# A change to a kernel

A Trainium2 kernel in Tile for eight cores. Each change is traced through the code before it is run; then its result is given, and at the end why.

## The inputs

From the reference program:

~~~python
D_MODEL = 2048
BATCH = 1
SEQ = 256
DEPTH = 1
D_MIX = D_MODEL
RET_HEADS = 8
RET_DK = 128
RET_DV = 128
RET_QK_WIDTH = RET_HEADS * RET_DK
RET_WIDTH = RET_HEADS * RET_DV
RET_CHUNK = 128
SWA_HEADS = 16
SWA_KV_HEADS = 2
SWA_HEAD_DIM = 64
SWA_WIDTH = SWA_HEADS * SWA_HEAD_DIM
SWA_KV_WIDTH = SWA_KV_HEADS * SWA_HEAD_DIM
WINDOW = 128
MEM_LEN = 256
XA_HEADS = 4
XA_HEAD_DIM = D_MODEL // XA_HEADS
D_FF = 5632
ROPE_THETA = 10000.0
EPS = 1e-6
IN_SIZES = [RET_QK_WIDTH, RET_QK_WIDTH, RET_WIDTH, RET_WIDTH, SWA_WIDTH, SWA_KV_WIDTH, SWA_KV_WIDTH]
IN_COLS = sum(IN_SIZES)
IN_SPLITS = [int(v) for v in np.cumsum(IN_SIZES)[:-1]]
kernel_name = "hymba_retention_swa_macaron_block"
_drawn_inputs = setup_float32
def setup_float32(seed: int = 0) -> dict:
    key = jax.random.key(0)
    ks = jax.random.split(key, 24)
    f32 = jnp.float32
    L, D = DEPTH, D_MODEL
    def w(k, shape, fan_in):
        return jax.random.normal(k, shape, f32) * (fan_in ** -0.5)
    def gain(k, shape):
        return 1.0 + 0.02 * jax.random.normal(k, shape, f32)
    return {
        "x": jax.random.normal(ks[0], (BATCH, SEQ, D), f32),
        "mem": jax.random.normal(ks[1], (BATCH, MEM_LEN, D), f32),
        "ffn1_norm": gain(ks[2], (L, D)),
        "ffn1_w_gate": w(ks[3], (L, D, D_FF), D),
        "ffn1_w_up": w(ks[4], (L, D, D_FF), D),
        "ffn1_w_down": w(ks[5], (L, D_FF, D), D_FF),
        "mix_norm": gain(ks[6], (L, D)),
        "w_in": w(ks[7], (L, D, IN_COLS), D),
        "ret_gn_gain": gain(ks[8], (L, RET_WIDTH)),
        "swa_sinks": 0.5 * jax.random.normal(ks[9], (L, SWA_HEADS), f32),
        "w_out": w(ks[10], (L, D_MIX, D), D_MIX),
        "xa_norm": gain(ks[11], (L, D)),
        "mem_norm": gain(ks[12], (L, D)),
        "xa_wq": w(ks[13], (L, D, D), D),
        "xa_wkv": w(ks[14], (L, D, 2 * D), D),
        "xa_wo": w(ks[15], (L, D, D), D),
        "ffn2_norm": gain(ks[16], (L, D)),
        "ffn2_w_gate": w(ks[17], (L, D, D_FF), D),
        "ffn2_w_up": w(ks[18], (L, D, D_FF), D),
        "ffn2_w_down": w(ks[19], (L, D_FF, D), D_FF),
        "final_norm": gain(ks[20], (D,)),
    }
def setup_float32(seed=0):
    import zlib
    import numpy as np
    out = dict(_drawn_inputs(seed))
    spreads = {}
    factors = {'ffn1_norm': 5.414,
     'mix_norm': 3.41,
     'ret_gn_gain': 7.801,
     'swa_sinks': 62.656,
     'xa_norm': 8.0,
     'mem_norm': 8.0,
     'ffn2_norm': 7.964,
     'final_norm': 8.242}
    for name, (base, spread) in spreads.items():
        noise = np.random.default_rng([zlib.crc32(name.encode()), seed]).standard_normal(out[name].shape)
        drawn = base * np.exp(spread * noise) if base else spread * noise
        out[name] = __import__('jax').numpy.asarray(drawn.astype(out[name].dtype))
    for name, factor in factors.items():
        out[name] = (out[name] * factor).astype(out[name].dtype)
    return out
def setup_inputs():
    return {k: jnp.asarray(v).astype(jnp.bfloat16) for k, v in setup_float32(0).items()}
~~~

## The kernel

This version passes the check below. Parts that the changes do not touch are left out, as marked.

~~~python
import numpy as np
import ml_dtypes
from concourse import mybir
import concourse.bass as bass
from concourse.expressions import smin
from concourse.replica_groups import get_cc_xor_peer_info
G8 = [list(range(8))]
G2 = [[0, 1], [2, 3], [4, 5], [6, 7]]
BF = mybir.dt.bfloat16
F16 = mybir.dt.float16
F32 = mybir.dt.float32
U16 = mybir.dt.uint16
AF = mybir.ActivationFunctionType
ALU = mybir.AluOpType
AX = mybir.AxisListType
ET = mybir.EngineType
EPS = 1e-6
DUMP = None
def input_shard_spec():
    A = ("core_a", "core_b", "hbm")
    return {
        "ffn1_w_gate": (None, None, A),
# ... lines 23 to 37 left out
def make_tables():
    d = np.arange(128)
    pos = np.arange(256, dtype=np.float32)
    def rope_tab(dim):
# ... lines 42 to 46 left out
        return np.tile(cc, (128 // dim, 1)), np.tile(ss, (128 // dim, 1))
# ... lines 48 to 80 left out
def kernel(tc, ins, outs):
# ... lines 82 to 89 left out
    def dump(name, ap):
        if DUMP is not None:
            DUMP(name, ap)
    SYNC = mybir.DependencyInfo(mybir.DependencyClass.Sync, mybir.DependencyReason.DATA)
    clk = dict(pe=0.0, dve=0.0, act=0.0, pool=0.0, dma=0.0)
# ... lines 95 to 97 left out
    LAT = dict(pe=0.2, dve=0.13, act=0.13, pool=0.15)
    def ready(x):
        return rdy.get(x.tensor.name, 0.0)
    def account(e, outs_, ins_, cost):
        t = max([clk[e]] + [ready(x) for x in ins_]) + cost
        clk[e] = t
        for o in outs_:
            rdy[o.tensor.name] = t + LAT[e]
    class Eng:
        def __init__(self, name, eng):
            self.name, self.eng = name, eng
# ... lines 109 to 125 left out
    V, S, P = Eng("dve", nc.vector), Eng("act", nc.scalar), Eng("pool", nc.gpsimd)
    def mm(o, lhsT, rhs, start=True, stop=True):
        account("pe", [o], [lhsT, rhs], o.free_size() * (0.00052 if lhsT.dtype != F32 else 0.0021))
        pe_last[0] = nc.tensor.matmul(o, lhsT, rhs, start=start, stop=stop)
    def tr(o, src, eye):
        account("pe", [o], [src], o.free_size() * (0.00052 if src.dtype != F32 else 0.0021))
        pe_last[0] = nc.tensor.transpose(o, src, eye)
    def exchanged(stream, moves):
        sig = max(clk["pool"], arrived.get(stream, 0.0))
        clk["pool"] = sig + 0.2
        for ds, ss, us in moves:
            t = max([clk["pool"], sig + 1.2] + [ready(x) for x in ss])
            clk["pool"] = t + 0.1
            end = max(clk["dma"], t + 0.4) + us
            clk["dma"] = max(clk["dma"], clk["pe"]) + us
            for d in ds:
                rdy[d.tensor.name] = end + 0.9
            arrived[stream] = end + 0.7
# ... lines 144 to 149 left out
    ):
        def ps(dt=F32, n=512, name="ps"):
            return pp.tile([128, n], dt, name=name, tag="ps")
        def at(shape, dt, name, tag=None, bufs=None):
            return ap.tile(list(shape), dt, name=name, tag=tag or name, bufs=bufs)
        def big(name, shape, dt):
            return at(shape, dt, name, "big8", 3)
        def s4(name, shape, dt):
            return at(shape, dt, name, "s4", 7)
        def hg4(name):
            return at((128, 16, 128), F16, name, "hg4", 4)
        def two(name, shape, dt):
            return at(shape, dt, name, "two", 2)
        def one(name, shape=(128, 256), dt=F32):
            return at(shape, dt, name, "one", 6)
        def half(name, shape=(128, 128), dt=F32):
            return at(shape, dt, name, "half", 12)
        def qtr(name, shape=(128, 128), dt=F16):
            return at(shape, dt, name, "qtr", 6)
        def col(name, n=2):
            return at((128, n), F32, name, "col", 32)
        xtok = big("xtok", [128, 2, 2048], BF)
        xv = ins["x"][0].rearrange("(t p) n -> p t n", p=128)
# ... lines 173 to 186 left out
        CROW = (0, 128, 320, 448, 576, 256)
        GOFF = (0, 128, 768, 896, 1024)
        UOFF = (1152, 1280, 384, 512, 640)
        SEGS = (("gate", 0, 320, 0), ("up", 256, 448, 320), ("gate", 320, 384, 768), ("up", 0, 256, 1152))
        def gu_tile(n):
            return [wp.tile([128, 4, 1408], BF, name=f"{n}_w{q}", tag="wgu", bufs=4) for q in range(4)]
        def gu_load(W, n, k0, kn, seg):
            nm, lo, wd, dst = SEGS[seg]
            v = ins[f"{n}_w_{nm}"][0].rearrange("(k p) n -> p k n", p=128)
            kk = k0 % 4
            return nc.sync.dma_start(out=W[k0 // 4][:, kk : kk + kn, dst : dst + wd], in_=v[:, k0 : k0 + kn, lo : lo + wd])
        def w8(name, shape=(128, 16, 256)):
            return wp.tile(list(shape), BF, name=name, tag="w8", bufs=7)
# ... lines 200 to 213 left out
        loads = []
        late = {}
        avail = {}
        def later(us, f):
            loads.append((us, f))
        win = [None] * 3
# ... lines 220 to 226 left out
        def ld_win(s, kc):
            if kc == 0:
                win[s] = w8(f"win{s}")
            late[f"win{s}{kc}"] = True
            return nc.sync.dma_start(out=win[s][:, 8 * kc : 8 * kc + 8], in_=wiv[:, 8 * kc : 8 * kc + 8, bass.ds(segoff[s], 256)])
# ... lines 232 to 242 left out
        later(0.4, lambda: nc.sync.dma_start(out=mask[:], in_=mask_d[:]))
        def ld(key, f):
            def go():
                late[key], ins_ = f()
                return ins_
            return go
        def ld_mtok():
            t = big("mtok", [128, 2, 2048], BF)
            return t, nc.sync.dma_start(out=t[:], in_=ins["mem"][0].rearrange("(t p) n -> p t n", p=128))
        def ld_wkv(i):
            t = w8(f"wkv{i}")
            return t, nc.sync.dma_start(out=t[:], in_=ins["xa_wkv"][0].rearrange("(k p) n -> p k n", p=128)[:, :, bass.ds(pid * 256 + 2048 * i, 256)])
        def ld_wout():
            t = w8("wout")
            return t, nc.sync.dma_start(out=t[:], in_=ins["w_out"][0].rearrange("(k p) n -> p k n", p=128))
        def ld_wq():
            t = w8("wq", (128, 8, 512))
            return t, nc.sync.dma_start(out=t[:], in_=ins["xa_wq"][0].rearrange("(k p) n -> p k n", p=128))
        wov = ins["xa_wo"][0].rearrange("(k p) (s m c) -> p k s m c", p=128, s=8, m=2)
        def ld_wo(k):
            late[f"wo{k}"] = True
            if k == 0:
                late["wo"] = w8("wo", (128, 4, 1024))
            return nc.sync.dma_start(out=late["wo"][:, k].rearrange("p (s c) -> p s c", s=8), in_=wov[:, k, :, bass.ds(mm_, 1), :].rearrange("p s m c -> p s (m c)"))
        def ld_gu2(q, sg):
            late[f"gu{q}{sg}"] = True
            if q == 0 and sg == 0:
                late["f2W"] = gu_tile("f2")
            return gu_load(late["f2W"], "ffn2", 4 * q, 4, sg)
        def ld_dn2(c):
            late[f"dn{c}"] = True
            if c % 2 == 0:
                late[f"f2d{c // 2}"] = w8(f"f2d{c // 2}", (128, 2, 8, 256))
            t = late[f"f2d{c // 2}"]
            v = ins["ffn2_w_down"][0].rearrange("(r x) n -> x r n", x=704)
            if c < 5:
                return nc.sync.dma_start(out=t[:, c % 2], in_=v[CROW[c] : CROW[c] + 128])
            return nc.sync.dma_start(out=t[0:64, 1], in_=v[256:320])
        def gu2(qs, sgs=range(4)):
            for q in qs:
                for sg in sgs:
                    later(1.2, lambda q=q, sg=sg: ld_gu2(q, sg))
        later(3.2, ld("wk", lambda: ld_wkv(0)))
        gu2((0, 1))
        later(3.2, ld("wv", lambda: ld_wkv(1)))
        later(3.2, ld("wq", ld_wq))
        later(3.2, ld("wout", ld_wout))
        for k in range(4):
            later(1.6, lambda k=k: ld_wo(k))
        gu2((2, 3))
        for c in range(6):
            later(1.6, lambda c=c: ld_dn2(c))
        def pump(force=None):
            while loads and clk["dma"] < clk["pe"] + 2.0:
                us, f = loads.pop(0)
                before = set(late)
                i = f()
                tc.add_manual_dep(i.ins, pe_last[0].ins.name, SYNC, reason="pace")
                clk["dma"] = max(clk["dma"], clk["pe"]) + us
                for key in set(late) - before:
                    avail[key] = clk["dma"] + 2.2
# ... lines 304 to 324 left out
        def diag(c, name):
            dg = half(name + "_dg")
            V.tensor_scalar(dg[:], eye32[:], c, None, ALU.mult)
            return dg
        def spread(cols, name):
            pb = ps()
            for i, c in enumerate(cols):
                mm(pb[:, i * 128 : i * 128 + 128], ones32[:], diag(c, name)[:])
            return pb
# ... lines 334 to 369 left out
        def x_spread(T):
            r, s = rx[T]
            pb = spread([r[:], s[:]], "x")
            rhox[T] = half("rhox")
            V.tensor_copy(rhox[T][:], pb[:, 0:128])
            sx[T] = at([128, 128], F32, f"sx{T}")
            V.tensor_copy(sx[T][:], pb[:, 128:256])
            px = ps(BF, 1024)
            for b in range(2):
                tr(px[:, b * 128 : b * 128 + 128], h0[T][:, b * 128 : b * 128 + 128], eyeb[:])
            h = at([128, 2, 128], F32, "h0", "hs", 4)
            V.tensor_copy(h[:].rearrange("p b t -> p (b t)"), px[:, 0:256])
            h0[T] = h
        GROUPS = ((0, 1), (2, 3), (4, 5))
        def ffn_mm(pt, W, hg, gi, k):
            Wk = W[k // 4][:, k % 4]
            st, sp_ = k == 0, k == 15
            if gi < 2:
                a, b = GROUPS[gi]
                offs = (GOFF[a], GOFF[b], UOFF[a], UOFF[b])
            else:
                offs = (GOFF[4], UOFF[4], 256)
            for i, o in enumerate(offs):
                mm(pt[:, i * 128 : i * 128 + 128], Wk[:, o : o + 128], hg[:, k, :], start=(st and i == 0), stop=(sp_ and i == len(offs) - 1))
        def glu_parts(pt, gi, rho):
            n = 2 if gi < 2 else 1
            def part(g, u, rg, ru, sl, dst):
                gs = one("gs")
                us = half("us", (128, 256), F16)
                th = half("th", (128, 256), F16)
                v = lambda t: t[sl, 0 : 128 * n].rearrange("p (a b) -> p a b", a=n)
                V.tensor_tensor(v(gs), g.rearrange("p (a b) -> p a b", a=n), rg, ALU.mult)
                S.activation(th[sl, 0 : 128 * n], gs[sl, 0 : 128 * n], AF.Tanh, scale=0.5)
                V.tensor_tensor(v(us), u.rearrange("p (a b) -> p a b", a=n), ru, ALU.mult)
                return th, gs, us, sl, n, dst
            hl = half(f"hid{gi}", (128, 256), F16)
            bc = lambda lo, hi, m: rho[lo:hi, None, :].to_broadcast([hi - lo, m, 128])
            full, low = slice(0, 128), slice(0, 64)
            if gi < 2:
                return hl, [part(pt[:, 0:256], pt[:, 256:512], bc(0, 128, 2), bc(0, 128, 2), full, hl[:])]
            return hl, [
                part(pt[:, 0:128], pt[:, 128:256], bc(0, 128, 1), bc(0, 128, 1), full, hl[:, 0:128]),
                part(pt[0:64, 256:384], pt[64:128, 256:384], bc(0, 64, 1), bc(64, 128, 1), low, hl[0:64, 128:256]),
            ]
        def glu_done(parts):
            for th, gs, us, sl, n, dst in parts:
                w = half("w", (128, 256), F16)
                V.scalar_tensor_tensor(w[sl, 0 : 128 * n], th[sl, 0 : 128 * n], 1.0, gs[sl, 0 : 128 * n], ALU.add, ALU.mult)
                V.tensor_tensor(dst, w[sl, 0 : 128 * n], us[sl, 0 : 128 * n], ALU.mult)
        def residual(po, h, name, factor):
            hn = at([128, 2, 128], F32, name, "hs", 4)
            V.scalar_tensor_tensor(hn[:].rearrange("p b t -> p (b t)"), po, factor, h[:].rearrange("p b t -> p (b t)"), ALU.mult, ALU.add)
            return hn
        def gather(pairs, us, stream):
            with tc.collective(replica_groups=G8, shared_outs=[d for d, _ in pairs], sems=len(pairs), stream=stream) as cc:
                for i, (d, s_) in enumerate(pairs):
                    inc = cc.remote_dma_broadcast_einops(d, s_, remote_sem=cc.sems[i], repeat="R p f -> S p R f")
                    cc.wait_inc(cc.sems[i], inc, acquire=[d])
            exchanged(stream, [([d], [s_], us / len(pairs)) for d, s_ in pairs])
        def alltoall(dst, src, us, stream):
            with tc.collective(replica_groups=G8, shared_outs=[dst], sems=1, stream=stream) as cc:
                inc = cc.remote_dma_broadcast_einops(dst, src, remote_sem=cc.sems[0], rearrange="R p S f -> S p R f")
                cc.wait_inc(cc.sems[0], inc, acquire=[dst])
            exchanged(stream, [([dst], [src], us)])
        def norm_loc(h, gain, T):
            loc = half("hgloc", (128, 2, 128), F16)
            for b in range(2):
                V.scalar_tensor_tensor(loc[:, b], h[:, b], gain[:, b : b + 1], sx[T][:], ALU.mult, ALU.mult)
            return loc, square(h)
        def norm_send(loc, sq, name, T):
            hg = hg4("hg_" + name)
            pr_ = ps()
            for b in range(2):
                mm(pr_[0:1, 0:128], onesb[:, 0:1], sq[:, b], start=(b == 0), stop=(b == 1))
            row = half("ssrow", (1, 128))
            V.tensor_copy(row[:], pr_[0:1, 0:128])
            rows = half("ssr", (8, 128))
            with tc.collective(replica_groups=G8, shared_outs=[hg[:], rows[:]], sems=2, stream=T) as cc:
                d = hg[:].rearrange("p (r b) t -> p r (b t)", b=2)
                inc = cc.remote_dma_broadcast_einops(d, loc[:].rearrange("p b t -> p (b t)"), remote_sem=cc.sems[0], repeat="R p f -> S p R f")
                inc2 = cc.remote_dma_broadcast_einops(rows[:], row[:], remote_sem=cc.sems[1], repeat="R p f -> S (R p) f")
                cc.wait_inc(cc.sems[0], inc, acquire=[hg[:]])
                cc.wait_inc(cc.sems[1], inc2, acquire=[rows[:]])
            exchanged(T, [([hg[:]], [loc[:]], 1.5), ([rows[:]], [row[:]], 0.2)])
            return hg, rows
        def square(h):
            sq = half("sq", (128, 2, 128), BF)
            S.activation(sq[:], h[:], AF.Square)
            return sq
        def rho_task(rows, name, T, spread_too, more=None):
            yield "pe", [rows]
            pc = ps()
            mm(pc[:, 0:1], rows[:], ones32[0:8, 0:1])
            r = rstd_col(pc[:, 0:1], "rs_" + name)
            yield "dve", [r]
            rho = col("rho_" + name, 1)
            V.tensor_tensor(rho[:], r[:], isx[T][:], ALU.mult)
            if more is not None:
                m = col("rhom_" + name, 1)
                V.tensor_scalar(m[:], rho[:], more, None, ALU.mult)
                shared[f"rhom_{name}{T}"] = m
            shared[f"rho_{name}{T}"] = rho
            if spread_too:
                dg = diag(rho[:], name)
                yield "pe", [dg]
                pb = ps()
                mm(pb[:, 0:128], ones32[:], dg[:])
                o = half(name + "_bc")
                V.tensor_copy(o[:], pb[:, 0:128])
                shared[f"rb_{name}{T}"] = o
# ... lines 480 to 497 left out
        for k in range(4, 8):
            for gi in range(3):
                ffn_mm(fp[0][gi], f1W, hgx[0], gi, k)
            if k >= 6:
                for kk in range(4 * k - 24, 4 * k - 20):
                    ffn_mm(fp[1][0], f1W, hgx[1], 0, kk)
        for k in range(8, 16):
            for gi in range(3):
                ffn_mm(fp[0][gi], f1W, hgx[0], gi, k)
            ffn_mm(fp[1][0], f1W, hgx[1], 0, k)
            if k >= 14:
                x_spread(k - 14)
        clk["dma"] = clk["pe"] + 1.0
        shared = {}
        bc2 = lambda t: t[:, None, :].to_broadcast([128, 2, 128])
        v2 = lambda t: t.rearrange("p (a b) -> p a b", a=2)
        def rope(direct, rotated, cosT, sinT, name):
            t1, t2 = one("t1"), one("t2")
            V.tensor_tensor(v2(t2[:]), v2(rotated), bc2(sinT), ALU.mult)
            V.tensor_tensor(v2(t1[:]), v2(direct), bc2(cosT), ALU.mult)
            dst = at([128, 2, 128], F16, name)
            V.tensor_tensor(dst[:].rearrange("p a b -> p (a b)"), t1[:], t2[:], ALU.add)
            return dst
        def tables(T):
            yield "dve", [f"rb_n1{T}"]
            rb = shared[f"rb_n1{T}"]
            tabs = []
            for i, src in enumerate((coss, sins, cosr, sinr)):
                tb = at([128, 128], F32, f"rtab{i}")
                V.tensor_tensor(tb[:], src[:, T * 128 : T * 128 + 128], rb[:], ALU.mult)
                tabs.append(tb)
                shared[f"tab{i}{T}"] = tb
        def swa(T):
            nb = T + 1
            nk = 128 * nb
            ko = 128 * (1 - T)
            yield "pe", [f"SQ{T}", f"SKV{T}", f"tab1{T}"]
            SQ, SKV, rho = shared[f"SQ{T}"], shared[f"SKV{T}"], shared[f"rho_n1{T}"]
            tabs = [shared[f"tab{i}{T}"] for i in range(2)]
            pt = ps()
            mm(pt[:, 0:128], eye16, SQ[:])
            mm(pt[:, 128:256], sel[:, 0:128], SKV[:, 0])
            mm(pt[:, 256:384], pswa, SQ[:])
            mm(pt[:, 384:512], sel[:, 128:256], SKV[:, 0])
            pv = ps()
            mm(pv[:, 0:64], SKV[:, 1], sel[:, 256:320])
            sqk = rope(pt[:, 0:256], pt[:, 256:512], tabs[0], tabs[1], f"sqk{T}")
            shared["skr", T] = sqk
            sv = at([128, 64], F16, f"sv{T}")
            V.tensor_scalar(sv[:], pv[:, 0:64], rho[:], None, ALU.mult)
            shared["sv", T] = sv
            sm = at((128, 2, 257), F32, "sm")
            V.tensor_copy(sm[:, :, nk], sinkb[:])
            yield "pe", [sqk]
            scs = []
            for h in range(2):
                sc = ps()
                hp = slice(64 * h, 64 * h + 64)
                for t in range(nb):
                    mm(sc[:, t * 128 : t * 128 + 128], sqk[hp, 0, :], shared["skr", t][hp, 1, :])
                scs.append(sc)
# ... lines 559 to 568 left out
            for h in range(2):
                S.activation(pe[:, h, 0 : nk + 1], sm[:, h, 0 : nk + 1], AF.Exp, bias=nmx[:, h : h + 1], accum_out=ls[:, h : h + 1])
            yield "dve", [ls]
            rl = col("rl")
            V.reciprocal(rl[:], ls[:])
            pn = one("pn", (128, 2, 256), F16)
            for h in range(2):
                V.tensor_scalar(pn[:, h, 0:nk], pe[:, h, 0:nk], rl[:, h : h + 1], None, ALU.mult)
            yield "pe", [pn]
            ptp = ps(F16, 1024)
            for h in range(2):
                for kb in range(nb):
                    i = h * nb + kb
                    tr(ptp[:, i * 128 : i * 128 + 128], pn[:, h, kb * 128 : kb * 128 + 128], eye16)
            pT = one("pT", (128, 4, 128), F16)
            V.tensor_copy(pT[:, 0 : 2 * nb].rearrange("p a b -> p (a b)"), ptp[:, 0 : 256 * nb])
            yield "pe", [pT]
            pso = ps()
            for h in range(2):
                for kb in range(nb):
                    mm(pso[64 * h : 64 * h + 64, 0:128], shared["sv", kb][:], pT[:, h * nb + kb, :], start=(kb == 0), stop=(kb == nb - 1))
            mswa = qtr("mswa")
# ... lines 591 to 594 left out
        def ret(T):
            nb = T + 1
            nk = 128 * nb
            yield "pe", [f"QK{T}", f"VG{T}", f"tab3{T}"]
            QK, VG, rho, rb = shared[f"QK{T}"], shared[f"VG{T}"], shared[f"rho_n1{T}"], shared[f"rb_n1{T}"]
            pt = ps()
            mm(pt[:, 0:256], prot, QK[:].rearrange("p a b -> p (a b)"))
            mm(pt[:, 256:384], VG[:, 0], cmat)
            qk = rope(QK[:].rearrange("p a b -> p (a b)"), pt[:, 0:256], shared[f"tab2{T}"], shared[f"tab3{T}"], f"qk{T}")
            shared["kr", T] = qk
            v_ = at([128, 128], F16, f"v{T}")
            V.tensor_scalar(v_[:], pt[:, 256:384], rho[:], None, ALU.mult)
            shared["v", T] = v_
            yield "pe", [qk]
            sc = ps()
            for t in range(nb):
                mm(sc[:, t * 128 : t * 128 + 128], shared["kr", t][:, 1], qk[:, 0])
            rp = half("rp", (128, 256), F16)
            V.tensor_tensor(rp[:, 0:nk], sc[:, 0:nk], dmt[:, 128 * T : 128 * T + nk], ALU.mult)
            yield "dve", []
            gr = half("gr")
            V.tensor_tensor(gr[:], VG[:, 1], rb[:], ALU.mult)
            gth = half("gth")
            S.activation(gth[:], gr[:], AF.Tanh, scale=0.5)
            yield "pe", [rp]
            pro = ps()
            for t in range(nb):
                mm(pro[:, 0:128], rp[:, t * 128 : t * 128 + 128], shared["v", t][:], start=(t == 0), stop=(t == nb - 1))
            osq = qtr("osq")
            vs = col("vs", 1)
            S.activation(osq[:], pro[:, 0:128], AF.Square, accum_out=vs[:])
            yield "dve", [vs]
            grs = rstd_col(vs[:], "grs", scale=1.0 / 128)
            yield "dve", [gth]
            gw = half("gw")
            V.scalar_tensor_tensor(gw[:], gth[:], 1.0, gr[:], ALU.add, ALU.mult)
            gw2 = half("gw2")
            V.tensor_scalar(gw2[:], gw[:], hgn[:], None, ALU.mult)
            yield "dve", [grs]
            on = qtr("on")
            V.tensor_scalar(on[:], pro[:, 0:128], grs[:], None, ALU.mult)
            yield "pe", [on]
            ptr = ps(F16, 1024)
            tr(ptr[:, 0:128], on[:], eye16)
            mret = qtr("mret")
            V.tensor_tensor(mret[:], ptr[:, 0:128], gw2[:], ALU.mult)
            m = two("mix_ret", [128, 8, 128], F16)
            gather([(m[:], mret[:])], 0.75, 2 + T)
            shared[f"mret{T}"] = m
        def exchange(T, raw0, raw12):
            sq_, skv_ = qtr("SQ"), half("SKV", (128, 2, 128), F16)
            qk_, vg_ = half("QK", (128, 2, 128), F16), half("VG", (128, 2, 128), F16)
            with tc.collective(replica_groups=G8, alternate_barrier_sems=True, stream=4 + T, shared_outs=[sq_[:], skv_[:], qk_[:], vg_[:]], sems=2) as cc:
                for arm in tc.SwitchCoreId([ET.Pool], n=128):
                    m = arm.logical % 2
                    for x in (1, 0):
                        to = get_cc_xor_peer_info(arm.logical, x)
                        b = m ^ x
                        def send(dst, src, sem):
                            cc.remote_dma(dst, src, remote_sem=sem, pid=to.peer_pid, routing_id=to.peer_routing_id, dma_engine_mask=to.peer_dma_mask)
                        if m == 0:
                            send(sq_[:], raw0[:, b], cc.sems[0])
                            send(qk_[:], raw12[:, b], cc.sems[1])
                        else:
                            send(skv_[:], raw0[:], cc.sems[0])
                            send(vg_[:], raw12[:, b], cc.sems[1])
                cc.wait_inc(cc.sems[0], 32, acquire=[sq_[:], skv_[:]])
                cc.wait_inc(cc.sems[1], 32, acquire=[qk_[:], vg_[:]])
            exchanged(4 + T, [([sq_[:], skv_[:], qk_[:], vg_[:]], [raw0[:], raw12[:]], 0.8)])
            shared[f"SQ{T}"], shared[f"SKV{T}"], shared[f"QK{T}"], shared[f"VG{T}"] = sq_, skv_, qk_, vg_
        def chain(T):
            p = 2 * T
            if T == 1:
                for gi in (1, 2):
                    for k4 in range(0, 16, 8):
                        for k in range(k4, k4 + 8):
                            ffn_mm(fp[1][gi], f1W, hgx[1], gi, k)
                        yield "pe", []
            hl = []
            for gi in range(3):
                h, pr_ = glu_parts(fp[T][gi], gi, rhox[T])
                yield "dve", [pr_[-1][0]]
                glu_done(pr_)
                hl.append(h)
                if gi < 2:
                    yield "dve", [fp[T][gi + 1]]
            xs = s4("dxs", [128, 16, 128], F16)
            xr = s4("dxr", [128, 8, 256], F16)
            for q in range(4):
                yield "pe", hl
                po = ps(name="po")
                for c in range(6):
                    np_ = 128 if c < 5 else 64
                    for j in range(4):
                        n = (4 * q + j) * 128
                        w = f1d[c // 2][0:np_, c % 2, n : n + 128]
                        mm(po[:, j * 128 : j * 128 + 128], w, hl[c // 2][0:np_, (c % 2) * 128 : (c % 2) * 128 + 128], start=(c == 0 and j == 0), stop=(c == 5 and j == 3))
                dst = xs[:, 4 * q : 4 * q + 4].rearrange("p a b -> p (a b)")
                if q % 2 == 0:
                    V.tensor_scalar(dst, po[:], 0.25, None, ALU.mult)
                else:
                    S.activation(dst, po[:], AF.Copy, scale=0.25)
            alltoall(xr[:], xs[:].rearrange("p (s b) t -> p s (b t)", b=2), 1.5, T)
            yield "pe", [xr]
            po = ps(name="po")
            for r in range(8):
                mm(po[:, 0:256], eyeb[:], xr[:, r], start=(r == 0), stop=(r == 7))
            h1 = residual(po[:, 0:256], h0[T], "h1", 1.0)
            loc, sq = norm_loc(h1, g_own["mix"], T)
            yield "pe", [sq]
            hg1, rows = norm_send(loc, sq, "n1", T)
            yield [(rho_task(rows, "n1", T, True), p), (tables(T), p)]
            pa, pbk = ps(), ps()
            raw0 = half("raw0", (128, 2, 128), F16)
            raw12 = one("raw12", (128, 2, 2, 128), F16)
            for b in range(2):
                yield "pe", [hg1, "win01"]
                for k in range(16):
                    mm(pa[:, b * 128 : b * 128 + 128], win[0][:, k, b * 128 : b * 128 + 128], hg1[:, k, :], start=(k == 0), stop=(k == 15))
# ... lines 714 to 716 left out
                    yield "pe", [f"win{1 + s}1"]
                    i = 2 * b + s
                    for k in range(16):
                        mm(pbk[:, i * 128 : i * 128 + 128], win[1 + s][:, k, b * 128 : b * 128 + 128], hg1[:, k, :], start=(k == 0), stop=(k == 15))
            S.activation(raw12[:].rearrange("p b s t -> p (b s t)"), pbk[:], AF.Copy)
            exchange(T, raw0, raw12)
            yield [(swa(T), p), (ret(T), p)]
            wout = None
            po = None
            for s, key in ((0, f"mret{T}"), (1, f"mswa{T}")):
                yield "pe", [key, "wout"]
                if s == 0:
                    wout = late["wout"]
                    po = ps(name="po")
                m = shared[key]
                for r in range(8):
                    for b in range(2):
                        mm(po[:, b * 128 : b * 128 + 128], wout[:, s * 8 + r, b * 128 : b * 128 + 128], m[:, r], start=(s == 0 and r == 0 and b == 0), stop=(s == 1 and r == 7 and b == 1))
            h2 = residual(po[:, 0:256], h1, "h2", 1.0)
            loc, sq = norm_loc(h2, g_own["xa"], T)
            yield "pe", [sq]
            hg2, rows = norm_send(loc, sq, "n2", T)
            yield [(rho_task(rows, "n2", T, False, 512.0 ** -0.5), p)]
            yield "pe", [hg2, "Af"]
            Af = shared["Af"]
            sc = ps()
            for k in range(16):
                mm(sc[:, 0:256], hg2[:, k], Af[:, k], start=(k == 0), stop=(k == 15))
            yield "dve", [sc]
            mx = col("xmx", 1)
            V.tensor_reduce(mx[:], sc[:, 0:256], AX.X, ALU.max)
            yield "dve", [mx, f"rhom_n2{T}"]
            rhoc = shared[f"rhom_n2{T}"]
            nmx = col("xnmx", 1)
# ... lines 751 to 769 left out
            for q in range(2):
                pt = ps()
                for j in range(4):
                    S_ = 4 * q + j
                    for mb in range(2):
                        mm(pt[:, j * 128 : j * 128 + 128], Bl[:, mb, S_ * 128 : S_ * 128 + 128], pT[:, mb], start=(mb == 0), stop=(mb == 1))
                dst = xs[:, 4 * q : 4 * q + 4].rearrange("p a b -> p (a b)")
                if q == 0:
                    V.tensor_copy(dst, pt[:])
                else:
                    S.activation(dst, pt[:], AF.Copy)
            alltoall(xr[:], xs[:], 0.8, T)
            yield "pe", [xr]
            po = ps(name="po")
            for b in range(2):
                for hh in range(4):
                    mm(po[:, b * 128 : b * 128 + 128], eyeb[:], xr[:, 2 * hh + b], start=(hh == 0), stop=(hh == 3))
            h3 = residual(po[:, 0:256], h2, "h3", 1.0)
            loc, sq = norm_loc(h3, g_own["ffn2"], T)
            yield "pe", [sq]
            hg3, rows = norm_send(loc, sq, "n3", T)
            yield [(rho_task(rows, "n3", T, True), p)]
            hida = []
            for gi in range(3):
                for k8 in range(0, 16, 8):
                    yield "pe", [hg3, "gu33"]
                    if k8 == 0:
                        f2W = late["f2W"]
                        pt = ps(name="fps")
                    for k in range(k8, k8 + 8):
                        ffn_mm(pt, f2W, hg3, gi, k)
                hd = s4(f"hida{gi}", [128, 8, 256], F16)
                hida.append(hd)
                yield [(glu2(pt, gi, T, hd), p)]
            po = None
            for c in range(6):
                yield "pe", [f"hida{c // 2}{T}", "dn5"]
                if c == 0:
                    po = ps(name="po")
                for r in range(8):
                    for b in range(2):
                        np_ = 128 if c < 5 else 64
                        wsrc = late[f"f2d{c // 2}"][0:np_, c % 2, r, b * 128 : b * 128 + 128]
                        rhs = hida[c // 2][0:np_, r, (c % 2) * 128 : (c % 2) * 128 + 128]
                        mm(po[:, b * 128 : b * 128 + 128], wsrc, rhs, start=(c == 0 and r == 0 and b == 0), stop=(c == 5 and r == 7 and b == 1))
            h4 = residual(po[:, 0:256], h3, "h4", 0.25)
            yall = big(f"yall{T}", [128, 8, 258], U16)
            nc.gpsimd.memset(yall[:], 0)
            loc, sq = norm_loc(h4, g_own["final"], T)
            yield "pe", [sq]
            yt = ps(F16, 1024)
            for b in range(2):
                tr(yt[:, b * 128 : b * 128 + 128], loc[:, b], eye16)
# ... lines 823 to 845 left out
            for i, eng in enumerate((nc.sync, nc.scalar)):
                V.tensor_scalar(yo[:, 4 * i : 4 * i + 4], yall[:, 4 * i : 4 * i + 4, 0:256].bitcast(F16), rho[:], None, ALU.mult)
                eng.dma_start(out=out[0, T * 128 : T * 128 + 128, 1024 * i : 1024 * i + 1024], in_=yo[:, 4 * i : 4 * i + 4].rearrange("p r c -> p (r c)"))
        def glu2(pt, gi, T, hd):
            yield "dve", [pt, f"rb_n3{T}"]
            hl, parts = glu_parts(pt, gi, shared[f"rb_n3{T}"])
            yield "dve", [parts[-1][0]]
            glu_done(parts)
            if gi < 2:
                gather([(hd[:], hl[:])], 1.5, T if gi == 0 else 2 + T)
            else:
                gather([(hd[:, :, 0:128], hl[:, 0:128]), (hd[0:64, :, 128:256], hl[0:64, 128:256])], 1.1, T)
            shared[f"hida{gi}{T}"] = hd
        def memory():
# ... lines 860 to 881 left out
            for q in range(8):
# ... lines 883 to 887 left out
                        mm(pt[:, o : o + 128], mtok[:, t, (2 * q + k) * 128 : (2 * q + k) * 128 + 128], dg[t][:], start=(k + t == 0), stop=(k + t == 2))
                if q % 2 == 0:
                    V.tensor_tensor(hgm[:, 2 * q : 2 * q + 2, :], pt[:].rearrange("p (k t) -> p k t", k=2), gT[:, 2 * q : 2 * q + 2, None].to_broadcast([128, 2, 256]), ALU.mult)
                else:
                    for k in range(2):
                        S.activation(hgm[:, 2 * q + k, :], pt[:, 256 * k : 256 * k + 256], AF.Copy, scale=gT[:, 2 * q + k : 2 * q + k + 1])
            kvl = two("kvl", [128, 2, 2, 256], F16)
            kvf = s4("kvf", [128, 2, 4, 256], F16)
            for i, key in enumerate(("wk", "wv")):
                pt = None
                for b in range(2):
                    for k8 in range(0, 16, 8):
                        yield "pe", [hgm, key]
                        if pt is None:
                            pt = ps()
                        for k in range(k8, k8 + 8):
                            mm(pt[:, b * 256 : b * 256 + 256], late[key][:, k, b * 128 : b * 128 + 128], hgm[:, k, :], start=(k == 0), stop=(k == 15))
                S.activation(kvl[:, i].rearrange("p b t -> p (b t)"), pt[:], AF.Copy)
            pair_exchange(kvf, [kvl[:, 0], kvl[:, 1]], lambda m, i: kvf[:, i, 2 * m : 2 * m + 2])
            wqT = None
            for e in range(4):
                yield "pe", ["wq"]
                if wqT is None:
                    wqT = big("wqT", [128, 4, 1024], BF)
                pt = ps(BF, 1024)
                for k in range(8):
                    tr(pt[:, k * 128 : k * 128 + 128], late["wq"][:, k, e * 128 : e * 128 + 128], eyeb[:])
                V.tensor_copy(wqT[:, e, 0:512], pt[:, 0:512])
                S.activation(wqT[:, e, 512:1024], pt[:, 512:1024], AF.Copy)
            Al = s4("Al", [128, 8, 256], F16)
            Af = big("Af", [128, 16, 256], F16)
            for k2 in range(4):
                yield "pe", [kvf, wqT]
                pt = ps()
                for kk in range(2):
                    k = 2 * k2 + kk
                    for e in range(4):
                        mm(pt[:, kk * 256 : kk * 256 + 256], wqT[:, e, k * 128 : k * 128 + 128], kvf[:, 0, e], start=(e == 0), stop=(e == 3))
                S.activation(Al[:, 2 * k2 : 2 * k2 + 2].rearrange("p a b -> p (a b)"), pt[:], AF.Copy)
            pair_exchange(Af, [Al[:]], lambda m, i: Af[:, 8 * m : 8 * m + 8])
            shared["Af"] = Af
            Bl = s4("Bl", [128, 2, 1024], F16)
            for mb in range(2):
                for nb in range(2):
                    yield "pe", ["wo3"]
                    pt = ps()
                    for e in range(4):
                        mm(pt[:], kvf[:, 1, e, mb * 128 : mb * 128 + 128], late["wo"][:, e, nb * 512 : nb * 512 + 512], start=(e == 0), stop=(e == 3))
                    S.activation(Bl[:, mb, nb * 512 : nb * 512 + 512], pt[:], AF.Copy)
            shared["Bl"] = Bl
        def pair_exchange(dst, locs, slot):
            with tc.collective(replica_groups=G8, alternate_barrier_sems=True, stream=6, shared_outs=[dst[:]], sems=1) as cc:
                for arm in tc.SwitchCoreId([ET.Pool], n=128):
                    m = arm.logical % 2
                    for x in (1, 0):
                        to = get_cc_xor_peer_info(arm.logical, x)
                        for i, l in enumerate(locs):
                            cc.remote_dma(slot(m, i), l, remote_sem=cc.sems[0], pid=to.peer_pid, routing_id=to.peer_routing_id, dma_engine_mask=to.peer_dma_mask)
                cc.wait_inc(cc.sems[0], 32 * len(locs), acquire=[dst[:]])
            exchanged(6, [([dst[:]], locs, 1.5)])
        class Task:
            def __init__(self, gen, prio):
                self.gen, self.prio, self.eng, self.need = gen, prio, "pe", []
                self.name = gen.__name__
            def start(self):
                t = clk[self.eng]
                for x in self.need:
                    if isinstance(x, str):
                        if x in shared:
                            t = max(t, ready(shared[x][:]))
                        elif x in avail:
                            t = max(t, avail[x])
                        else:
                            return None
                    else:
                        t = max(t, ready(x[:]))
                return t
        tasks = [Task(chain(0), 0), Task(chain(1), 2), Task(memory(), 1)]
        while tasks:
            pump()
            cand = [(st + 0.15 * t.prio, i) for i, t in enumerate(tasks) for st in [t.start()] if st is not None]
            if not cand:
                clk["pe"] += 0.5
                continue
            t = tasks[min(cand)[1]]
            n0, t0 = pe_last[0], t.start()
            try:
                y = next(t.gen)
                while isinstance(y, list):
                    tasks += [Task(g, p) for g, p in y]
                    for k in tasks[-len(y):]:
                        k.eng, k.need = next(k.gen)
                    y = next(t.gen)
                t.eng, t.need = y
            except StopIteration:
                tasks.remove(t)
            if DUMP is not None and pe_last[0] is not n0:
                DUMP(("seg", t.prio, t.name, t0, clk["pe"], pe_last[0].ins.name))
        while loads:
            clk["dma"] = clk["pe"]
            pump()
~~~

## The check

Each version is built for the chip and then run in the instruction-level simulator with its race detector on. The run must end, and the outputs must be finite and agree with the reference within bounds. A version can fail by a data race, a semaphore race, a deadlock, NaN or inf, wrong values, a read of memory that it has not written, or a refusal by the build. The simulator fills memory that was never written with NaN and refuses most reads of bytes that still belong to an earlier tile. Tile gives a tile its slot at its first write; tiles of one tag take their slots in the order in which the code first writes them, while other ready work may be reordered; a deadlock over slots is found when the kernel is built.

## Change 1, to the kernel above

~~~diff
--- before.py
+++ after.py
@@ -157,13 +157,13 @@
         def s4(name, shape, dt):
             return at(shape, dt, name, "s4", 7)
         def hg4(name):
-            return at((128, 16, 128), F16, name, "hg4", 4)
+            return at((128, 16, 128), F16, name, "hg4", 3)
         def two(name, shape, dt):
             return at(shape, dt, name, "two", 2)
         def one(name, shape=(128, 256), dt=F32):
             return at(shape, dt, name, "one", 6)
         def half(name, shape=(128, 128), dt=F32):
-            return at(shape, dt, name, "half", 12)
+            return at(shape, dt, name, "half", 13)
         def qtr(name, shape=(128, 128), dt=F16):
             return at(shape, dt, name, "qtr", 6)
         def col(name, n=2):
@@ -284,8 +284,8 @@
                     later(1.2, lambda q=q, sg=sg: ld_gu2(q, sg))
         later(3.2, ld("wk", lambda: ld_wkv(0)))
         gu2((0, 1))
+        later(3.2, ld("wq", ld_wq))
         later(3.2, ld("wv", lambda: ld_wkv(1)))
-        later(3.2, ld("wq", ld_wq))
         later(3.2, ld("wout", ld_wout))
         for k in range(4):
             later(1.6, lambda k=k: ld_wo(k))
@@ -402,7 +402,7 @@
                 S.activation(th[sl, 0 : 128 * n], gs[sl, 0 : 128 * n], AF.Tanh, scale=0.5)
                 V.tensor_tensor(v(us), u.rearrange("p (a b) -> p a b", a=n), ru, ALU.mult)
                 return th, gs, us, sl, n, dst
-            hl = half(f"hid{gi}", (128, 256), F16)
+            hl = at((128, 256), F16, f"hid{gi}", "hid", 6)
             bc = lambda lo, hi, m: rho[lo:hi, None, :].to_broadcast([hi - lo, m, 128])
             full, low = slice(0, 128), slice(0, 64)
             if gi < 2:
@@ -413,7 +413,7 @@
             ]
         def glu_done(parts):
             for th, gs, us, sl, n, dst in parts:
-                w = half("w", (128, 256), F16)
+                w = th
                 V.scalar_tensor_tensor(w[sl, 0 : 128 * n], th[sl, 0 : 128 * n], 1.0, gs[sl, 0 : 128 * n], ALU.add, ALU.mult)
                 V.tensor_tensor(dst, w[sl, 0 : 128 * n], us[sl, 0 : 128 * n], ALU.mult)
         def residual(po, h, name, factor):
@@ -509,6 +509,7 @@
                 x_spread(k - 14)
         clk["dma"] = clk["pe"] + 1.0
         shared = {}
+        left = {0: 86.0, 1: 84.0, 2: 75.0}
         bc2 = lambda t: t[:, None, :].to_broadcast([128, 2, 128])
         v2 = lambda t: t.rearrange("p (a b) -> p a b", a=2)
         def rope(direct, rotated, cosT, sinT, name):
@@ -519,7 +520,7 @@
             V.tensor_tensor(dst[:].rearrange("p a b -> p (a b)"), t1[:], t2[:], ALU.add)
             return dst
         def tables(T):
-            yield "dve", [f"rb_n1{T}"]
+            yield "dve", [f"rb_n1{T}"] + (["ta0", "tb0"] if T else [])
             rb = shared[f"rb_n1{T}"]
             tabs = []
             for i, src in enumerate((coss, sins, cosr, sinr)):
@@ -531,7 +532,7 @@
             nb = T + 1
             nk = 128 * nb
             ko = 128 * (1 - T)
-            yield "pe", [f"SQ{T}", f"SKV{T}", f"tab1{T}"]
+            yield "pe", [f"SQ{T}", f"SKV{T}", f"tab1{T}"] + (["sm0"] if T else [])
             SQ, SKV, rho = shared[f"SQ{T}"], shared[f"SKV{T}"], shared[f"rho_n1{T}"]
             tabs = [shared[f"tab{i}{T}"] for i in range(2)]
             pt = ps()
@@ -542,7 +543,7 @@
             pv = ps()
             mm(pv[:, 0:64], SKV[:, 1], sel[:, 256:320])
             sqk = rope(pt[:, 0:256], pt[:, 256:512], tabs[0], tabs[1], f"sqk{T}")
-            shared["skr", T] = sqk
+            shared["skr", T] = shared[f"ta{T}"] = sqk
             sv = at([128, 64], F16, f"sv{T}")
             V.tensor_scalar(sv[:], pv[:, 0:64], rho[:], None, ALU.mult)
             shared["sv", T] = sv
@@ -574,6 +575,7 @@
             pn = one("pn", (128, 2, 256), F16)
             for h in range(2):
                 V.tensor_scalar(pn[:, h, 0:nk], pe[:, h, 0:nk], rl[:, h : h + 1], None, ALU.mult)
+            shared[f"sm{T}"] = pn
             yield "pe", [pn]
             ptp = ps(F16, 1024)
             for h in range(2):
@@ -601,7 +603,7 @@
             mm(pt[:, 0:256], prot, QK[:].rearrange("p a b -> p (a b)"))
             mm(pt[:, 256:384], VG[:, 0], cmat)
             qk = rope(QK[:].rearrange("p a b -> p (a b)"), pt[:, 0:256], shared[f"tab2{T}"], shared[f"tab3{T}"], f"qk{T}")
-            shared["kr", T] = qk
+            shared["kr", T] = shared[f"tb{T}"] = qk
             v_ = at([128, 128], F16, f"v{T}")
             V.tensor_scalar(v_[:], pt[:, 256:384], rho[:], None, ALU.mult)
             shared["v", T] = v_
@@ -663,13 +665,14 @@
             exchanged(4 + T, [([sq_[:], skv_[:], qk_[:], vg_[:]], [raw0[:], raw12[:]], 0.8)])
             shared[f"SQ{T}"], shared[f"SKV{T}"], shared[f"QK{T}"], shared[f"VG{T}"] = sq_, skv_, qk_, vg_
         def chain(T):
-            p = 2 * T
+            p = T
             if T == 1:
                 for gi in (1, 2):
                     for k4 in range(0, 16, 8):
                         for k in range(k4, k4 + 8):
                             ffn_mm(fp[1][gi], f1W, hgx[1], gi, k)
                         yield "pe", []
+            left[T] = 80.0
             hl = []
             for gi in range(3):
                 h, pr_ = glu_parts(fp[T][gi], gi, rhox[T])
@@ -695,6 +698,7 @@
                 else:
                     S.activation(dst, po[:], AF.Copy, scale=0.25)
             alltoall(xr[:], xs[:].rearrange("p (s b) t -> p s (b t)", b=2), 1.5, T)
+            left[T] = 68.0
             yield "pe", [xr]
             po = ps(name="po")
             for r in range(8):
@@ -704,6 +708,7 @@
             yield "pe", [sq]
             hg1, rows = norm_send(loc, sq, "n1", T)
             yield [(rho_task(rows, "n1", T, True), p), (tables(T), p)]
+            left[T] = 63.0
             pa, pbk = ps(), ps()
             raw0 = half("raw0", (128, 2, 128), F16)
             raw12 = one("raw12", (128, 2, 2, 128), F16)
@@ -720,12 +725,14 @@
                         mm(pbk[:, i * 128 : i * 128 + 128], win[1 + s][:, k, b * 128 : b * 128 + 128], hg1[:, k, :], start=(k == 0), stop=(k == 15))
             S.activation(raw12[:].rearrange("p b s t -> p (b s t)"), pbk[:], AF.Copy)
             exchange(T, raw0, raw12)
+            left[T] = 56.0
             yield [(swa(T), p), (ret(T), p)]
             wout = None
             po = None
             for s, key in ((0, f"mret{T}"), (1, f"mswa{T}")):
                 yield "pe", [key, "wout"]
                 if s == 0:
+                    left[T] = 44.0
                     wout = late["wout"]
                     po = ps(name="po")
                 m = shared[key]
@@ -738,6 +745,7 @@
             hg2, rows = norm_send(loc, sq, "n2", T)
             yield [(rho_task(rows, "n2", T, False, 512.0 ** -0.5), p)]
             yield "pe", [hg2, "Af"]
+            left[T] = 38.0
             Af = shared["Af"]
             sc = ps()
             for k in range(16):
@@ -779,6 +787,7 @@
                 else:
                     S.activation(dst, pt[:], AF.Copy)
             alltoall(xr[:], xs[:], 0.8, T)
+            left[T] = 31.0
             yield "pe", [xr]
             po = ps(name="po")
             for b in range(2):
@@ -789,6 +798,7 @@
             yield "pe", [sq]
             hg3, rows = norm_send(loc, sq, "n3", T)
             yield [(rho_task(rows, "n3", T, True), p)]
+            left[T] = 27.0
             hida = []
             for gi in range(3):
                 for k8 in range(0, 16, 8):
@@ -801,6 +811,7 @@
                 hd = s4(f"hida{gi}", [128, 8, 256], F16)
                 hida.append(hd)
                 yield [(glu2(pt, gi, T, hd), p)]
+            left[T] = 15.0
             po = None
             for c in range(6):
                 yield "pe", [f"hida{c // 2}{T}", "dn5"]
@@ -813,6 +824,7 @@
                         rhs = hida[c // 2][0:np_, r, (c % 2) * 128 : (c % 2) * 128 + 128]
                         mm(po[:, b * 128 : b * 128 + 128], wsrc, rhs, start=(c == 0 and r == 0 and b == 0), stop=(c == 5 and r == 7 and b == 1))
             h4 = residual(po[:, 0:256], h3, "h4", 0.25)
+            left[T] = 6.0
             yall = big(f"yall{T}", [128, 8, 258], U16)
             nc.gpsimd.memset(yall[:], 0)
             loc, sq = norm_loc(h4, g_own["final"], T)
@@ -891,9 +903,10 @@
                 else:
                     for k in range(2):
                         S.activation(hgm[:, 2 * q + k, :], pt[:, 256 * k : 256 * k + 256], AF.Copy, scale=gT[:, 2 * q + k : 2 * q + k + 1])
+            left[2] = 66.0
             kvl = two("kvl", [128, 2, 2, 256], F16)
-            kvf = s4("kvf", [128, 2, 4, 256], F16)
-            for i, key in enumerate(("wk", "wv")):
+            kf, vf = (s4(n, (128, 4, 256), F16) for n in ("kf", "vf"))
+            def project(i, key):
                 pt = None
                 for b in range(2):
                     for k8 in range(0, 16, 8):
@@ -903,7 +916,9 @@
                         for k in range(k8, k8 + 8):
                             mm(pt[:, b * 256 : b * 256 + 256], late[key][:, k, b * 128 : b * 128 + 128], hgm[:, k, :], start=(k == 0), stop=(k == 15))
                 S.activation(kvl[:, i].rearrange("p b t -> p (b t)"), pt[:], AF.Copy)
-            pair_exchange(kvf, [kvl[:, 0], kvl[:, 1]], lambda m, i: kvf[:, i, 2 * m : 2 * m + 2])
+            yield from project(0, "wk")
+            pair_exchange(kf, [kvl[:, 0]], lambda m, i: kf[:, 2 * m : 2 * m + 2])
+            left[2] = 58.0
             wqT = None
             for e in range(4):
                 yield "pe", ["wq"]
@@ -914,25 +929,30 @@
                     tr(pt[:, k * 128 : k * 128 + 128], late["wq"][:, k, e * 128 : e * 128 + 128], eyeb[:])
                 V.tensor_copy(wqT[:, e, 0:512], pt[:, 0:512])
                 S.activation(wqT[:, e, 512:1024], pt[:, 512:1024], AF.Copy)
+            left[2] = 54.0
+            yield from project(1, "wv")
+            pair_exchange(vf, [kvl[:, 1]], lambda m, i: vf[:, 2 * m : 2 * m + 2])
+            left[2] = 48.0
             Al = s4("Al", [128, 8, 256], F16)
             Af = big("Af", [128, 16, 256], F16)
             for k2 in range(4):
-                yield "pe", [kvf, wqT]
+                yield "pe", [kf, wqT]
                 pt = ps()
                 for kk in range(2):
                     k = 2 * k2 + kk
                     for e in range(4):
-                        mm(pt[:, kk * 256 : kk * 256 + 256], wqT[:, e, k * 128 : k * 128 + 128], kvf[:, 0, e], start=(e == 0), stop=(e == 3))
+                        mm(pt[:, kk * 256 : kk * 256 + 256], wqT[:, e, k * 128 : k * 128 + 128], kf[:, e], start=(e == 0), stop=(e == 3))
                 S.activation(Al[:, 2 * k2 : 2 * k2 + 2].rearrange("p a b -> p (a b)"), pt[:], AF.Copy)
             pair_exchange(Af, [Al[:]], lambda m, i: Af[:, 8 * m : 8 * m + 8])
             shared["Af"] = Af
+            left[2] = 40.0
             Bl = s4("Bl", [128, 2, 1024], F16)
             for mb in range(2):
                 for nb in range(2):
                     yield "pe", ["wo3"]
                     pt = ps()
                     for e in range(4):
-                        mm(pt[:], kvf[:, 1, e, mb * 128 : mb * 128 + 128], late["wo"][:, e, nb * 512 : nb * 512 + 512], start=(e == 0), stop=(e == 3))
+                        mm(pt[:], vf[:, e, mb * 128 : mb * 128 + 128], late["wo"][:, e, nb * 512 : nb * 512 + 512], start=(e == 0), stop=(e == 3))
                     S.activation(Bl[:, mb, nb * 512 : nb * 512 + 512], pt[:], AF.Copy)
             shared["Bl"] = Bl
         def pair_exchange(dst, locs, slot):
@@ -944,7 +964,7 @@
                         for i, l in enumerate(locs):
                             cc.remote_dma(slot(m, i), l, remote_sem=cc.sems[0], pid=to.peer_pid, routing_id=to.peer_routing_id, dma_engine_mask=to.peer_dma_mask)
                 cc.wait_inc(cc.sems[0], 32 * len(locs), acquire=[dst[:]])
-            exchanged(6, [([dst[:]], locs, 1.5)])
+            exchanged(6, [([dst[:]], locs, 0.75 * len(locs) if len(locs[0].shape) > 3 else 1.0)])
         class Task:
             def __init__(self, gen, prio):
                 self.gen, self.prio, self.eng, self.need = gen, prio, "pe", []
@@ -962,10 +982,10 @@
                     else:
                         t = max(t, ready(x[:]))
                 return t
-        tasks = [Task(chain(0), 0), Task(chain(1), 2), Task(memory(), 1)]
+        tasks = [Task(chain(0), 0), Task(chain(1), 1), Task(memory(), 2)]
         while tasks:
             pump()
-            cand = [(st + 0.15 * t.prio, i) for i, t in enumerate(tasks) for st in [t.start()] if st is not None]
+            cand = [(st - 0.02 * left[t.prio], i) for i, t in enumerate(tasks) for st in [t.start()] if st is not None]
             if not cand:
                 clk["pe"] += 0.5
                 continue
@@ -983,6 +1003,6 @@
                 tasks.remove(t)
             if DUMP is not None and pe_last[0] is not n0:
                 DUMP(("seg", t.prio, t.name, t0, clk["pe"], pe_last[0].ins.name))
-        while loads:
-            clk["dma"] = clk["pe"]
-            pump()
+        assert not loads
+        if DUMP is not None:
+            print("MODEL END", clk)
~~~

### Trace

1. The hunks in order:
   - `hg4` goes from 4 to 3 bufs and `half` from 12 to 13.
   - The `wq` load moves ahead of `wv` (tag `w8`, 7 slots).
   - `hl` moves to a new tag `hid` with 6 bufs. `w = th` computes in place.
   - `left` is a new dict of numbers used by the task picker.
   - `tables(1)` gains needs `ta0`, `tb0`; `swa(1)` gains `sm0`. Three keys are set for them.
   - Chain priority becomes `p = T`, and assignments to `left` are scattered through the tasks.
   - `kvf` splits into `kf` and `vf` (tag `s4`). `project` becomes a generator, and the order becomes K, wq transposes, V.
   - `pair_exchange` on stream 6 now runs three times, with a new modelled cost.
   - Task priorities change and the key becomes `st - 0.02 * left[t.prio]`. The trailing load loop becomes `assert not loads`.

2. Space. One `hg4` slot is 16*128*2 = 4096 bytes per partition, now removed. `hid` adds 6*512 = 3072 and `half` adds 512. The net is -512 bytes. `kf` and `vf` are 2048 bytes each inside 4096-byte `s4` slots, whose size and count stay the same. The total shrinks.

3. Do three `hg4` slots hold? The printed users are `hg_n1`, `hg_n2`, `hg_n3`; the allocations of `hgx` and `hgm` are left out and are counted here as if in this tag. `hgx[0]` has its last read in the loop `for k in range(8, 16)`, before any task. In a chain, `hg1` is last read by the win matmuls, emitted before `norm_send(loc, sq, "n2", T)`; `hg2` is last read by the `sc` matmuls before n3. `chain(1)` reads `hgx[1]` before its own n1. So each chain holds at most one, and `hgm` is the third. `hgm` now lives past the transposes until V, yet it is still one tile. Three are enough on any interleaving.

4. `hid`: a chain holds three `hl` tiles in FFN1, last read by the down matmuls, and three in `glu2`, long after. Two chains need at most 6, which equals the bufs.

5. In place: `V.scalar_tensor_tensor(w[...], th[...], 1.0, gs[...], ALU.add, ALU.mult)` with `w = th`. Output and first input are the same F16 bytes at the same pattern, so no element is overwritten before its own read, and both sit on the same partitions. `th` comes from the ScalarE Tanh; the next `V.tensor_tensor` reads `w`, a read after write that Tile tracks on the tile. The old `w` was F16 as well, so rounding is unchanged. For `gi == 2` the two parts own separate `th` tiles. VectorE may read and write these in SBUF.

6. `half` after the change loses `hl` and `w`, so demand falls while bufs rise. Could lockstep chains overfill it? At the exchange a chain holds `raw0`, `SKV`, `QK`, `VG` and either `rows` or `rb`, which is 5; two chains give 10. Three pending `glu2` tasks could hold 2+2+4 plus `rb`, but a second yield is ready soon after the first, and `glu_done` then frees them. Holding beyond 13 would also need a real cycle, if a waiting first write does not stop readers already fed. No such cycle shows, though an exact count depends on the model clock.

7. The `rtab{i}` and `sm` tiles share names between T=0 and T=1. Could `tables(1)` write before the readers of T=0 are emitted? `tables(1)` needs `ta0` and `tb0`, set right after the two `rope` calls that read the tables. `swa(1)` needs `tab11`, hence `ta0`, hence `shared["skr", 0]`; `("sv", 0)` is set in the same segment. `ret(1)` needs `tab31`, hence `tb0`, hence `("kr", 0)` and `("v", 0)`. So no KeyError and no reversed order. `sm0` is set after `pn`, the last read of the Exp result. Does chain 0 need anything from chain 1 to set these? No, so the picker cannot stall.

8. Load order. `wq` now takes the slot `wv` took; `wk` is released after the K projection, emitted before the transposes. `wv` can take the slot of `wq` once the four transposes are done, and these precede `project(1, "wv")`. Each load finds a slot whose last reader is earlier in the code.

9. Could the SP queue jam? The eight `gu2((0, 1))` loads precede `wq` and need `f1W[0]` and `f1W[1]`, read by `chain(1)` for `gi` 1 and 2. If the transposes took a `ps` slot first, a cycle could form. The key of `chain(1)` there is `clk["pe"] - 0.02*84` = pe - 1.68; memory at the transposes has `left[2] = 58`, at best pe - 1.16. The smaller key goes first, so those matmuls are emitted before the transposes.

10. `assert not loads`: the last entry is `dn5`, and both chains need `"dn5"` in `avail`, which only `pump` fills after popping it. When no task is startable, `clk["pe"] += 0.5` lets `pump` go on. The list is empty at the end.

11. `pair_exchange(kf, [kvl[:, 0]], ...)`: for x = 1 and 0, each core writes slot `kf[:, 2m:2m+2]` of its peer and itself. A core receives two DMAs, 16 each: 32 = `32 * len(locs)`. Source `[128,2,256]` and slot `[128,2,256]` match. m = 0 and m = 1 fill indices 0..3, all of `kf`; `vf` likewise. The Trainium skill warns that two DMAs sharing a semaphore can pass a partial wait; here the wait is for the full sum of both.

12. Does the V copy race with the K send? ScalarE writes `kvl[:, 1]` while the DMA reads `kvl[:, 0]`: disjoint bytes. `vf` is read only in the Bl matmuls after its `acquire=[dst[:]]`; the needs list there is `["wo3"]`, without `vf`, but Tile orders the read after the acquire.

13. Stream 6 runs kf, vf, Af with alternating barrier semaphores. The third reuses the first set, but a core reaches it only after passing the second, whose signals every core gives after the first. How the builder hands out `cc.sems` is not printed.

14. Other tags. `s4`: two chains' `dxs`/`dxr` are 4, plus `kf`, `vf`, `Al` = 7; `Bl` comes after `kf` and `Al` end. `two`: `kvl` lives longer across the transposes, but its release needs no data from the mix tiles. PSUM: `project` holds one `pt` across yields, as the earlier loop did, and `start` at b=1 clears only bits of a finished b=0.

15. Weighing: no certain fault is found. The riskiest new access is the one-buffer `rtab` and `sm` reuse with chains at near-equal priority, closed by `(["ta0", "tb0"] if T else [])` and `(["sm0"] if T else [])`. The residue is a slot deadlock under the new order. The forecast is that the version passes.

Verdict before the run: it passes the check (chance of passing: 79 in 100).

### Result

The version passed the check.

## Why change 1 passed

A near version deadlocked:

~~~text
concourse.bass_interp.DeadlockException: Deadlock detected!
Tile us_741 (needed by I-745, InstTensorTensor from kernel.py::112) is waiting for a slot of tag 'half' of pool 'act' (bufs=12); all of that tag's slots are held by hid0_675, hid0_695, hid1_685, hid1_710, rhox_515, th_720, th_726, th_736, th_742, us_719, us_725, us_735.
If the tiles on a line above must be live at the same time, raise bufs= for their tag or give some of them another tag.
Core 0, ins I-747, InstTensorScalarPtr from kernel.py::112 deadlocked waiting for instruction I-745, InstTensorTensor from kernel.py::112 to start in instruction I-747
[cut]
~~~

From that version to this one (the hunks that bear on the fault; 7 others are left out):

~~~diff
--- before.py
+++ after.py
@@ -164,5 +164,5 @@
             return at(shape, dt, name, "one", 6)
         def half(name, shape=(128, 128), dt=F32):
-            return at(shape, dt, name, "half", 12)
+            return at(shape, dt, name, "half", 13)
         def qtr(name, shape=(128, 128), dt=F16):
             return at(shape, dt, name, "qtr", 6)
@@ -403,5 +403,5 @@
                 V.tensor_tensor(v(us), u.rearrange("p (a b) -> p a b", a=n), ru, ALU.mult)
                 return th, gs, us, sl, n, dst
-            hl = half(f"hid{gi}", (128, 256), F16)
+            hl = at((128, 256), F16, f"hid{gi}", "hid", 6)
             bc = lambda lo, hi, m: rho[lo:hi, None, :].to_broadcast([hi - lo, m, 128])
             full, low = slice(0, 128), slice(0, 64)
@@ -414,5 +414,5 @@
         def glu_done(parts):
             for th, gs, us, sl, n, dst in parts:
-                w = half("w", (128, 256), F16)
+                w = th
                 V.scalar_tensor_tensor(w[sl, 0 : 128 * n], th[sl, 0 : 128 * n], 1.0, gs[sl, 0 : 128 * n], ALU.add, ALU.mult)
                 V.tensor_tensor(dst, w[sl, 0 : 128 * n], us[sl, 0 : 128 * n], ALU.mult)
~~~

The place that deadlocked is FFN1, where both chains reach `gi == 2` before either `glu_done` there. The slot rules that decide it are in the check's description and the message: a tile takes its slot at its first write, first writes of one tag keep the order of the code, and a full tag makes such a write wait.

In the near version one `half` tag of 12 carried `hl`, `us`, `th` and `w`. The message lists the 12 holders: two `hid0`, two `hid1`, `rhox_515`, four `th` and three `us`. `us_741`, written by I-745, is the thirteenth tile. The `th` and `us` tiles are freed only by `glu_done`. Core 0's I-747 (likely the `scalar_tensor_tensor` of `glu_done`, whose `w` is the next first write of `half`) waits for I-745 to start, so the tag cannot drain.

The passing version puts the hidden tiles in their own tag: `hl = at((128, 256), F16, f"hid{gi}", "hid", 6)`, three for each of two chains. `w = th` means `glu_done` asks for no new slot of `half`; its only first write is the hidden tile, in `hid`. At the same point `half` would hold `rhox_515`, four `th` and four `us`: 9 of 13. Whether the thirteenth buffer alone would have been enough was not run: it would have admitted `us_741`, whose write is the last printed read of `rhox_515`, and that slot could then have gone to `w`.

On a chip. No chip run of this version is shown, and a pass in the simulator leaves that open.

The trace in hindsight. The forecast was right, but on incomplete grounds. Steps 4 and 5 carried it: 6 `hid` slots, and `glu_done` computing in place.

Step 6 is too broad where it says "a waiting first write does not stop readers already fed": a reader that itself first-writes a tile of the same tag, or waits behind such a write, is stopped, and I-747 of the near run was likely one. In the passing version `glu_done` first-writes no `half` tile. Step 6 also never counted FFN1 with both chains at `gi == 2`, the place that broke: 9 of 13 here. Its doubt about a slot deadlock is settled for this build.

Step 15 ranked `rtab` and `sm` riskiest and called them "one-buffer", though the pool's default count is left out. Step 8's slot assignment and step 13's reuse of barrier semaphores are guesses; the `hgx` and `hgm` tags in step 3 are admitted as unseen.

To carry over. When a change lets two generator tasks interleave more closely, count every tile of a shared tag that both hold at the same yield, and check whether the instructions that free them need a new slot of that tag or wait behind one that does.
